# A change to a kernel

A Trainium2 kernel in Tile. Each change is traced through the code before it is run; then its result is given, and at the end why.

## The inputs

From the reference program:

~~~python
D_MODEL = 1024
BATCH = 1
SEQ = 512
DEPTH = 2
N_A = DEPTH // 2
N_B = DEPTH - N_A
POOL_WINDOWS = (2, 4, 8, 16)
POOL_GROUPS = len(POOL_WINDOWS)
GC = D_MODEL // POOL_GROUPS
N_HEADS = 16
HEAD_DIM = D_MODEL // N_HEADS
D_FF = 4 * D_MODEL
Q_BLOCK = 128
EPS = 1e-6
kernel_name = "yoco_pool_stickbreak_trunk"
_drawn_inputs = setup_inputs
def setup_inputs(seed: int = 0) -> dict:
    key = jax.random.key(seed)
    ks = jax.random.split(key, 16)
    D, HD = D_MODEL, N_HEADS * HEAD_DIM
    nrm = lambda k, shape, fan_in: jax.random.normal(k, shape, jnp.float32) * (fan_in ** -0.5)
    gain = lambda k, shape: 1.0 + 0.05 * jax.random.normal(k, shape, jnp.float32)
    return {
        "x": jax.random.normal(ks[0], (BATCH, SEQ, D), jnp.float32),
        "pool_w": nrm(ks[1], (N_A, POOL_GROUPS, GC, GC), GC),
        "pool_scale": 0.5 + jax.random.uniform(ks[2], (N_A, D), jnp.float32),
        "w_q": nrm(ks[3], (N_B, D, HD), D),
        "w_kv": nrm(ks[4], (D, 2 * HD), D),
        "kv_norm_g": gain(ks[5], (D,)),
        "w_o": nrm(ks[6], (N_B, HD, D), HD),
        "w_up": nrm(ks[7], (DEPTH, D, D_FF), D),
        "w_down": nrm(ks[8], (DEPTH, D_FF, D), D_FF),
        "mix_pre_g": gain(ks[9], (DEPTH, D)),
        "mix_post_g": gain(ks[10], (DEPTH, D)),
        "mlp_pre_g": gain(ks[11], (DEPTH, D)),
        "mlp_post_g": gain(ks[12], (DEPTH, D)),
    }
def setup_inputs(seed=0):
    import zlib
    import numpy as np
    out = dict(_drawn_inputs(seed))
    spreads = {}
    factors = {}
    for name, (base, spread) in spreads.items():
        noise = np.random.default_rng([zlib.crc32(name.encode()), seed]).standard_normal(out[name].shape)
        drawn = base * np.exp(spread * noise) if base else spread * noise
        out[name] = __import__('jax').numpy.asarray(drawn.astype(out[name].dtype))
    for name, factor in factors.items():
        out[name] = (out[name] * factor).astype(out[name].dtype)
    return out
~~~

## The kernel

This version passes the check below.

~~~python
from contextlib import ExitStack, nullcontext
from functools import partial
import numpy as np
import concourse.bass as bass
import concourse.tile as tile
from concourse import mybir
from concourse._compat import with_exitstack
F32 = mybir.dt.float32
F32R = mybir.dt.float32r
ACT = mybir.ActivationFunctionType
ALU = mybir.AluOpType
P = 128
D = 1024
S = 512
T = S // P
KC = D // P
FF = 4096
NJ = FF // P
GRP = 4
GROUPS = (2, 3, 3, 3, 3)
MOST = max(GROUPS)
HEADS = 16
HD = 64
PAIRS = HEADS // 2
WINDOWS = (2, 4, 8, 16)
EPS = 1e-6
TINY = 1e-24
TS = [slice(t * P, (t + 1) * P) for t in range(T)]
NS = [slice(0, 512), slice(512, 1024)]
SEG = {3: (0, 512), 2: (512, 384), 1: (896, 256), 0: (1152, 128)}
NSEG = 1280
MIX_ORDER = [
    (w[0], [int(w[1:])] if w[0] == "z" else [int(c) for c in w[1:]])
    for w in """z13 q00 q01 v0 r1 b0 q1 z3 p02 p00 v1 c02 e1 r0 c00 p01 b1 e0 p12 w0 c01 p10 c12 p11 c10 w1 m00 q2
    m01 c11 v2 s00 f10 f11 b2 q3 p21 g00 p22 s01 v3 g01 m11 c22 V0 b3 c21 f21 m10 a00 i0 g11 s11 k0 p32
    s10 p31 g10 m21 c32 c31 V1 a01 S00 f31 a11 p20 S01 a10 p30 S11 W0 m31 g21 S10 n00 c20 W1 c30 t00 f20
    n01 m20 s31 n10 h00 n11 i1 t01 l00 t11 s20 t10 f30 g31 m30 h10 k1 h01 h11 l01 s30 l10 s21 l11 i2 V3
    z6 u0 V2 g30 i3 a31 a21 S31 a30 S21 u1 g20 S30 a20 W3 S20 k2 n30 u2 W2 n31 n21 n20 t21 k3 t31 h21
    t30 h31 t20 l21 u3 h30 l31 h20 l30 l20""".split()
]
ATT_ORDER = [
    (w[0], int(w[1]), [int(c) for c in w[2:]])
    for w in """V001 K0 V02 P0 V03 S0 P1 T0 V101 S1 A0 P2 T1 V123 A1 S2 P3 T2 O00123 A2 S3 P4 V201 T3 A3
    S4 P5 T4 V223 S5 A4 P6 V301 T5 S6 A5 V323 P7 T6 E1""".split()
]
END_ORDER = [
    (w if w.startswith("d7") else w.rstrip("0123456789"), [int(c) for c in w if c.isdigit() and not w.startswith("d7")])
    for w in """D6 R0 R1 z1 z0 x01 z2 x00 x02 y02 sc0 A60 y01 y00 x11 oc60 A61 y11 x10 od60 E01 y10
    mu0 oc61 x12 E00 y12 od61 sc1 T00 hh6 T02 T01 ah00 O00 ah02 d7h ah01 O01 hl6 al02 F01 mu1 E11 ov01
    T11 al00 T10 ah11 al01 F11 ah10 al11 T12 A70 al10 ah12 d7l al12 ov00 A71 oc70 od70 O10 oc71 od71 F00
    ov10 hh7 O11 hl7 G01 ov11 G00 ev01 G11 ev00 s01 E10 ev11 s00 g01 s11 F10 V0 g00 G10 a01 O20 a00 S01
    ev10 S00 O21 ov20 s10 W0 g11 O30 V1 ov21 n01 g10 n00 t01 a11 t00 h01 O31 ov30 a10 S11 E20 ov31 i1
    l01 F20 S10 k1 G20 i0 W1 E21 ev20 R3 n11 k0 s20 F21 t11 h00 g20 G21 R2 E31 h11 l00 ev21 F31 n10 l11
    s21 t10 G31 h10 g21 V2 E30 ev31 a20 s31 F30 l10 S20 G30 a21 i2 u0 ev30 S21 k2 s30 W2 g31 V3 n20 g30
    u1 n21 a31 i3 a30 S31 k3 t20 S30 t21 h20 u2 W3 n31 l20 n30 h21 t31 t30 h31 l21 u3 h30 l31 l30""".split()
]
R_SCALE, R_MIX_POST0, R_MLP_PRE0, R_MLP_POST0, R_MIX_POST1, R_MLP_POST1 = range(6)
C_MIX_PRE0, C_KV, C_MIX_PRE1, C_MLP_PRE1 = range(4)
@with_exitstack
def trunk(ctx, tc, x, consts, grow, pw, wup, wdn, wq, wk, wv, wo, out):
    nc = tc.nc
    pool = lambda name, bufs=1, **kw: ctx.enter_context(tc.tile_pool(name=name, bufs=bufs, **kw))
    keep = pool("keep")
    work = pool("work")
    wts = pool("wts")
    psum = pool("psum", 8, space=bass.MemoryType.PSUM)
    dram = pool("dram", space=bass.MemoryType.DRAM)
    nc.scalar.preload_act_table_set("sigmoid_and_others")
    uid = [0]
    def name(s):
        uid[0] += 1
        return f"{s}{uid[0]}"
    def ps():
        return psum.tile([P, 512], F32, tag="ps", name=name("ps"))
    xt = [keep.tile([P, D], F32, tag=f"x{t}", name=f"x{t}") for t in range(T)]
    eye = keep.tile([P, P + 4 * KC], F32, tag="eye", name="eye")
    ident, gc = eye[:, :P], eye[:, P:]
    for n in NS:
        nc.sync.dma_start(xt[0][:, n], x[TS[0], n])
    mhalf = keep.tile([P, 1], F32, tag="mhalf", name="mhalf")
    nc.vector.memset(mhalf, -0.5)
    xn3 = work.tile([P, 3, D], F32, tag="xn3", name="xn3")
    turn = [0]
    def xn_tile():
        turn[0] += 1
        return xn3[:, turn[0] % 3]
    def spare_tile():
        return work.tile([P, D], F32, tag="spare", name=name("spare"))
    def gain_row(r, t=None):
        t = work.tile([P, D], F32, tag="grow", name=name("grow")) if t is None else t
        nc.sync.dma_start(t, grow[r : r + 1, :].broadcast_to((P, D)))
        return t
    behind, latest = {}, {}
    def weight(src, tiles, scaled=None):
        raw = wts.tile([P, D], F32, tag="raw", bufs=2, name=name("raw"))
        nc.sync.dma_start(raw, src)
        def later(engine):
            return tc.issue_after(behind[engine].ins) if engine in behind else nullcontext()
        if scaled is not None:
            with later("pool"):
                scaled(raw)
        hi, lo = tiles
        with later("act"):
            nc.scalar.copy(hi, raw)
        with later("dve"):
            nc.vector.tensor_tensor(out=lo, in0=raw, in1=hi.bitcast(F32), op=ALU.subtract)
        return hi, lo
    def gains(lo, n):
        def scaled(raw):
            for k in range(n):
                c = raw[:, k * D // n : (k + 1) * D // n]
                nc.scalar.mul(c, c, gc[:, lo + k : lo + k + 1])
        return scaled
    gate, queue, made, ahead, dn_pool, att_pool = [False], [], {}, 4, [None], [None]
    def want(key, src, scaled=None):
        queue.append((key, src, scaled))
    def place(k):
        if k[0] == "dn":
            return dn_pool[0].pop(0)
        if k == ("o", 6):
            both = att_pool[0].tile([P, 2, D], F32R, tag="v", bufs=2, name=name("w"))
        else:
            count[0] += 1
            fourth = k[0] in "vkqo" and count[0] % 4 == 0 or k[0] == "up" and k[2] == 1
            both = wts.tile([P, 2, D], F32R, tag="wx" if fourth else "w", bufs=1 if fourth else 3, name=name("w"))
        return [both[:, 0], both[:, 1]]
    apart, kept, going = [], {}, []
    def split_apart(mp):
        if going and going[0] is not None and going[0][1] == 3:
            k, _, raw, hi, _ = going.pop(0)
            kept[k] = dram.tile([2, P, D], F32, tag=f"kept{len(kept)}", name=name("kept"))
            for n, t in enumerate((hi.bitcast(F32), raw)):
                latest["sp"] = nc.sync.dma_start(kept[k][n], t)
        if apart:
            k, src, scaled = apart.pop(0)
            n = len(apart) % 5
            if n < 3:
                raw = mp.tile([P, D], F32, tag="apart", bufs=3, name=name("apart"))
            else:
                raw = spare_tile() if n == 3 else work.tile([P, D], F32, tag="grow", name=name("apart"))
            with tc.issue_after(latest["sp"].ins) if "sp" in latest else nullcontext():
                nc.sync.dma_start(raw, src)
            going.append([k, 0, raw, None, scaled])
        for x in going:
            k, n, raw, hi, scaled = x
            if n == 1:
                if scaled is not None:
                    scaled(raw)
            elif n == 2:
                hi = x[3] = apart_hi[0][:, len(kept) % 2]
                nc.scalar.copy(hi, raw)
                nc.vector.tensor_tensor(out=raw, in0=raw, in1=hi.bitcast(F32), op=ALU.subtract)
            x[1] += 1
    count, apart_hi = [0], [None]
    def make():
        k, src, scaled = queue.pop(0)
        if k in kept:
            made[k] = place(k)
            for n, t in enumerate(made[k]):
                latest["sp"] = nc.sync.dma_start(t.bitcast(F32), kept[k][n])
            return
        made[k] = weight(src, place(k), scaled)
    def fill(n=1):
        if gate[0]:
            behind.update(latest)
        for _ in range(n):
            if queue and len(made) < ahead and (queue[0][0][0] != "dn" or dn_pool[0]):
                make()
    def get(key):
        while key not in made:
            make()
        return made.pop(key)
    for l in range(2):
        if l == 1:
            n = len(queue)
            for what, i, part in ATT_ORDER:
                if what == "V" and 0 in part:
                    for h in range(2):
                        want(("v", i, h), wv[i, h], gains(C_KV * KC + 4 * h, 4))
                elif what == "P":
                    want(("k", i), wk[i], gains(C_KV * KC, KC))
                    want(("q", i), wq[i], gains(C_MIX_PRE1 * KC, KC))
                elif what == "O" or what == "E":
                    for c in range(2 * i, 2 * i + 2 if what == "O" else PAIRS):
                        want(("o", c), wo[c])
            apart.extend(x for x in queue[n:] if x[0] not in [("o", c) for c in range(2)])
            queue[n - GRP : n + GRP] = queue[n : n + GRP] + queue[n - GRP : n]
        for j in range(NJ):
            want(("up", l, j), wup[l, j])
        for j in range(NJ - GRP, NJ):
            want(("dn", l, j), wdn[l, j])
    def split(src, hi, lo):
        latest["act"] = nc.scalar.copy(hi, src)
        latest["dve"] = nc.vector.tensor_tensor(out=lo, in0=src, in1=hi.bitcast(F32), op=ALU.subtract)
    def square_sum(src, junk, st, col):
        latest["act"] = nc.scalar.activation(junk, src, ACT.Square, scale=D**-0.5, accum_out=st[:, col : col + 1])
    def total(st, col, eps, op=ALU.add):
        nc.gpsimd.tensor_scalar(
            out=st[:, col + 2 : col + 3], in0=st[:, col : col + 1], scalar1=st[:, col + 1 : col + 2],
            scalar2=eps, op0=ALU.add, op1=op,
        )
    def power(st, col):
        r = st[:, col + 3 : col + 4]
        latest["pool"] = nc.gpsimd.tensor_tensor(out=r, in0=st[:, col + 2 : col + 3], in1=mhalf, op=ALU.pow)
        return r
    def mm3(dst, ah, al, bh, bl, start, stop):
        nc.tensor.matmul(dst, ah, bh, start=start, stop=False)
        nc.tensor.matmul(dst, ah, bl, start=False, stop=False)
        nc.tensor.matmul(dst, al, bh, start=False, stop=stop)
    xnh = keep.tile([P, KC, S], F32R, tag="xnh", name="xnh")
    xnl = keep.tile([P, KC, S], F32R, tag="xnl", name="xnl")
    mlp_eps, normed_by, early = {}, {}, []
    class Update:
        def __init__(self, t, gpost, scaled, eps=EPS, gpre=None, final=False, xn=None, gcol=None):
            self.t, self.gpost, self.scaled, self.eps = t, gpost, scaled, eps
            self.gpre, self.gcol, self.final = gpre, gcol, final
            self.xn = xn_tile() if xn is None else xn
            self.st = keep.tile([P, 8], F32, tag=f"stat{t}", bufs=4, name=name("stat"))
            self.cuts = NS
            if final and t == T - 1:
                self.cuts, self.scaled = [NS[0], slice(512, 768), slice(768, 1024)], xn_tile()
        def squares_of(self, n, y):
            square_sum(y, self.xn[:, self.cuts[n]], self.st, (0, 1, 4)[n])
            if n == 1 and len(self.cuts) > 2:
                total(self.st, 0, self.eps)
        def product(self, n, y):
            cut = self.cuts[n]
            nc.vector.tensor_tensor(out=self.scaled[:, cut], in0=y, in1=self.gpost[:, cut], op=ALU.mult)
        def square(self, n, y):
            self.squares_of(n, y)
            self.product(n, y)
        def first_rstd(self):
            if len(self.cuts) == 2:
                total(self.st, 0, self.eps)
            else:
                both = self.st[:, 2:3]
                nc.gpsimd.tensor_tensor(out=both, in0=both, in1=self.st[:, 4:5], op=ALU.add)
            self.r = power(self.st, 0)
        def add_part(self, n):
            x, cut = xt[self.t], self.cuts[n]
            latest["dve"] = nc.vector.scalar_tensor_tensor(
                out=x[:, cut], in0=self.scaled[:, cut], scalar=self.r, in1=x[:, cut], op0=ALU.mult, op1=ALU.add
            )
        def squares_of_x(self, n):
            cut = self.cuts[n]
            square_sum(xt[self.t][:, cut], self.xn[:, cut], self.st, 4 + n)
        def add(self):
            self.first_rstd()
            for n, cut in enumerate(self.cuts):
                self.add_part(n)
                if self.final:
                    nc.sync.dma_start(out[TS[self.t], cut], xt[self.t][:, cut])
                else:
                    self.squares_of_x(n)
        def rstd(self):
            normed_by[self.t] = self
            if self.gpre is None and self.gcol is None:
                total(self.st, 4, EPS)
            else:
                total(self.st, 4, TINY, ALU.max)
            self.r = power(self.st, 4)
        def homogeneous_eps(self):
            m, q, r = self.st[:, 6:7], self.st[:, 0:1], self.r
            e = mlp_eps[self.t] = keep.tile([P, 1], F32, tag=f"eps{self.t}", bufs=2, name=name("eps"))
            nc.vector.tensor_scalar(out=q, in0=m, scalar1=EPS, scalar2=r, op0=ALU.add, op1=ALU.mult)
            nc.vector.tensor_scalar(out=q, in0=q, scalar1=r, scalar2=None, op0=ALU.mult)
            nc.vector.scalar_tensor_tensor(out=e, in0=q, scalar=EPS, in1=q, op0=ALU.mult, op1=ALU.mult)
        def norm_part(self, n):
            src, dst = xt[self.t][:, n], self.xn[:, n]
            if self.gpre is None:
                latest["act"] = nc.scalar.mul(dst, src, self.r)
            else:
                latest["dve"] = nc.vector.scalar_tensor_tensor(
                    out=dst, in0=src, scalar=self.r, in1=self.gpre[:, n], op0=ALU.mult, op1=ALU.mult
                )
        def norm(self):
            for n in NS:
                self.norm_part(n)
        def transposes(self, h):
            pt = ps()
            for c in range(4):
                k = 4 * h + c
                nc.tensor.transpose(pt[:, TS[c]], self.xn[:, k * P : (k + 1) * P], ident)
            return pt
        def parts(self, h, pt):
            ks = slice(4 * h, 4 * h + 4)
            return pt.rearrange("p (k c) -> p k c", k=4), xnh[:, ks, TS[self.t]], xnl[:, ks, TS[self.t]]
        def high(self, h, pt):
            v, hi, lo = self.parts(h, pt)
            if self.gcol is None:
                latest["act"] = nc.scalar.copy(hi, v)
                return
            for c in range(4):
                k = self.gcol + 4 * h + c
                latest["act"] = nc.scalar.mul(hi[:, c], v[:, c], gc[:, k : k + 1])
        def low(self, h, pt):
            v, hi, lo = self.parts(h, pt)
            if self.gcol is None:
                latest["dve"] = nc.vector.tensor_tensor(out=lo, in0=v, in1=hi.bitcast(F32), op=ALU.subtract)
                return
            for c in range(4):
                k = self.gcol + 4 * h + c
                latest["dve"] = nc.vector.scalar_tensor_tensor(
                    out=lo[:, c], in0=v[:, c], scalar=gc[:, k : k + 1], in1=hi[:, c].bitcast(F32),
                    op0=ALU.mult, op1=ALU.subtract,
                )
        def transpose(self):
            for h in range(2):
                pt = self.transposes(h)
                self.high(h, pt)
                self.low(h, pt)
    pending = {}
    def need(*tiles):
        for t in tiles:
            if t in pending:
                pending.pop(t).transpose()
    def contract(lhs, w, y, first, update=None, tiles=range(T), soon=False):
        last = len(lhs) - 1
        ups = {}
        for t in tiles:
            up = ups[t] = update(t, y[t]) if update is not None else None
            cuts = up.cuts if up is not None else NS
            pds = [ps()[:, : cut.stop - cut.start] for cut in cuts]
            def product(n, cs):
                for c in cs:
                    (lh, ll), (wh, wl) = lhs[c], w[c]
                    mm3(
                        pds[n], lh[:, TS[t]], ll[:, TS[t]], wh[:, cuts[n]], wl[:, cuts[n]],
                        c == 0, c == last,
                    )
            def evacuate(n):
                part = y[t][:, cuts[n]]
                if first:
                    nc.scalar.copy(part, pds[n])
                else:
                    nc.vector.tensor_tensor(out=part, in0=pds[n], in1=part, op=ALU.add)
                if up is not None:
                    up.square(n, part)
            normed = up is not None and not up.final
            if t == 0:
                product(0, range(last))
                product(1, range(last))
                product(0, [last])
            else:
                product(0, range(last + 1))
            if normed and t == T - 1 and not soon:
                ups[0].transpose()
            evacuate(0)
            if normed and t > 0:
                ups[t - 1].rstd()
                ups[t - 1].norm()
            if t == 0:
                product(1, [last])
            elif normed and t == T - 1:
                product(1, [0])
                ups[1].transpose()
                product(1, range(1, last + 1))
            else:
                product(1, range(last + 1))
                if normed and soon and t == 2:
                    ups[0].transpose()
            evacuate(1)
            for n in range(2, len(cuts)):
                product(n, range(last + 1))
                evacuate(n)
            if up is None:
                fill()
            else:
                up.add()
                if normed and t == T - 2:
                    behind.update(latest)
        if normed:
            ups[T - 1].rstd()
            ups[T - 1].norm()
            for t in (T - 2, T - 1):
                pending[t] = ups[t]
    def y_tiles():
        return [work.tile([P, D], F32, tag=f"y{t}", name=name(f"y{t}")) for t in range(T)]
    class Seven:
        PRODUCTS = (
            (0, "r11", "w11", 0, 0), (1, "s3", "t3", 1, 1), (0, "s2", "t2", 1, 0), (1, "r22", "t4", 1, 0),
            (0, "s1", "t1", 1, 1), (2, "r12", "w21", 0, 0), (0, "s4", "w22", 0, 1),
        )
        def __init__(self, l, first, n, mp):
            self.l, self.first, self.n, self.mp = l, first, n, mp
            self.banks, self.written, self.operands = {}, None, {}
        def load(self, second):
            n = self.n
            if second:
                w = self.w2 = xn3
            else:
                w = self.w1 = self.mp.tile([P, MOST, D], F32, tag="w1", name=name("w1"))
            src = wdn[self.l, self.first : self.first + 2 * n].rearrange("(n k) p d -> k p n d", k=2)
            nc.sync.dma_start(w[:, :n], src[1 if second else 0])
        def squares(self):
            self.r = self.mp.tile([P, 2, MOST, S], F32, tag="r", bufs=2, name=name("r"))
        def part(self, b):
            return self.r[:, b % 2, b // 2]
        def left(self, i):
            n, key = self.n, self.PRODUCTS[i][1]
            lo, hi = slice(0, S // 2), slice(S // 2, S)
            r11, r21, r12, r22 = (self.r[:, k, :n, h] for k in range(2) for h in (lo, hi))
            if i == 0:
                self.s1 = self.mp.tile([P, MOST, S // 2], F32, tag="s1", name=name("s1"))
            s1 = self.s1[:, :n]
            sub = lambda out, x, y, op=ALU.subtract: nc.vector.tensor_tensor(out=out, in0=x, in1=y, op=op)
            if key == "s3":
                sub(s1, r21, r22, ALU.add)
                sub(r21, r11, r21)
                sub(r11, s1, r11)
            elif key == "r22":
                sub(r11, r12, r11)
            src = {"r11": r11, "s3": r21, "s2": r11, "r22": r22, "s1": s1, "r12": r12, "s4": r11}[key]
            a = self.mp.tile([P, 2, MOST, S // 2], F32R, tag="a", bufs=2, name=name("a"))
            split(src, a[:, 0, :n], a[:, 1, :n])
            return a
        def right(self, i):
            n, key = self.n, self.PRODUCTS[i][2]
            w11, w12, w21, w22 = (w[:, :n, h] for w in (self.w1, self.w2) for h in NS)
            if i == 0:
                self.e = self.mp.tile([P, MOST, 512], F32, tag="e", name=name("e"))
            e = self.e[:, :n]
            combine = lambda out, x, y, op=ALU.subtract: nc.vector.tensor_tensor(out=out, in0=x, in1=y, op=op)
            if key == "t3":
                combine(e, w22, w12)
            elif key == "t2":
                combine(e, e, w11, ALU.add)
            elif key == "t4":
                combine(e, w21, e)
            elif key == "t1":
                combine(w12, w12, w11)
            src = {"w11": w11, "t3": e, "t2": e, "t4": e, "t1": w12, "w21": w21, "w22": w22}[key]
            w = self.mp.tile([P, 2, MOST, 512], F32R, tag="w", bufs=2, name=name("w"))
            split(src, w[:, 0, :n], w[:, 1, :n])
            return w
        def make(self, i):
            self.operands[i] = self.left(i), self.right(i)
        def product(self, i, y, first):
            a, w = self.operands.pop(i)
            at, _, _, tokens, half = self.PRODUCTS[i]
            start = at not in self.banks
            if start:
                self.banks[at] = [ps(), ps()]
            for t, bank in enumerate(self.banks[at]):
                for q in range(self.n):
                    for k, (x, z) in enumerate(((0, 0), (0, 1), (1, 0))):
                        nc.tensor.matmul(
                            bank, a[:, x, q, TS[t]], w[:, z, q], start=start and q == 0 and k == 0,
                            stop=q == self.n - 1 and k == 2, skip_group_check=True,
                        )
                part = y[2 * tokens + t][:, NS[half]]
                if first and (tokens, half, t) not in first:
                    nc.scalar.copy(part, bank)
                    first.add((tokens, half, t))
                else:
                    nc.vector.tensor_tensor(out=part, in0=bank, in1=part, op=ALU.add)
    def mlp(l, mp, update):
        gate[0] = False
        y = y_tiles()
        firsts = [2 * sum(GROUPS[:g]) for g in range(len(GROUPS))]
        plain = 2 * sum(GROUPS)
        groups = [Seven(l, firsts[g], n, mp) for g, n in enumerate(GROUPS)]
        steps = [n for n in range(1, 34)] if l == 0 else []
        squares = []
        written = {None}
        def up(j, pu=None):
            if pu is None:
                pu = ps()
                up_block(pu, get(("up", l, j)), slice(0, S))
            if j < plain:
                g = max(g for g, f in enumerate(firsts) if f <= j)
                r = groups[g].part(j - firsts[g])
            else:
                r = mp.tile([P, S], F32, tag="rp", name=name("rp"))
            nc.scalar.activation(r, pu, ACT.Relu)
            nc.scalar.activation(r, r, ACT.Square)
            if j >= plain:
                if j < plain + 3:
                    if j == plain:
                        squares.append(mp.tile([P, 3, 2, S], F32R, tag="r", bufs=2, name=name("sq")))
                    a = squares[0][:, j - plain]
                else:
                    a = work.tile([P, 2, S], F32R, tag="spare", name=name("sq"))
                split(r, a[:, 0], a[:, 1])
                squares.append((a[:, 0], a[:, 1]))
        entering = dict(normed_by)
        groups[0].load(0)
        groups[0].squares()
        if l == 0:
            apart_hi[0] = wts.tile([P, 2, D], F32R, tag="wx", name=name("wx"))
        need(0, 1)
        n0 = 2 * GROUPS[0]
        first = early[:]
        while len(first) < n0:
            first.append((ps(), get(("up", l, len(first)))))
        for j, (pu, w) in enumerate(first):
            if j == n0 - 1:
                need(2, 3)
                groups[0].load(1)
            if j >= len(early):
                up_block(pu, w, slice(0, S // 2))
        early.clear()
        for j, (pu, w) in enumerate(first):
            up_block(pu, w, slice(S // 2, S))
            up(j, pu)
            fill()
        with tc.issue_after(latest["act"].ins), tc.issue_after(latest["dve"].ins):
            for i in range(2):
                groups[0].make(i)
        for g, group in enumerate(groups):
            coming = groups[g + 1] if g + 1 < len(groups) else None
            if coming:
                coming.squares()
            ups = list(range(firsts[g + 1], firsts[g + 1] + 2 * GROUPS[g + 1]) if coming else range(plain, NJ))
            if g == 0:
                up(ups.pop(0))
                fill()
            else:
                with tc.issue_after(latest["dve"].ins):
                    while entering:
                        entering.popitem()[1].homogeneous_eps()
            for i in range(7):
                group.product(i, y, written if g == 0 else None)
                if 7 * g + i in steps:
                    with tc.issue_after(latest["act"].ins), tc.issue_after(latest["dve"].ins):
                        split_apart(mp)
                if ups:
                    up(ups.pop(0))
                if i + 2 < 7:
                    group.make(i + 2)
                    if i + 2 == 4 and coming:
                        coming.load(0)
                    if i + 2 == 6 and coming:
                        coming.load(1)
                elif coming:
                    coming.make(i + 2 - 7)
                elif i == 5:
                    piece = lambda tag, k, bufs=1: mp.tile([P, k, D], F32R, tag=tag, bufs=bufs, name=name("dn"))
                    w, e, x = piece("w1", 3), piece("e", 1), piece("w", 3, 2)
                    c, d = (piece("apart", 1, 3)[:, 0] for _ in range(2))
                    dn_pool[0] = [[w[:, 0], w[:, 1]], [w[:, 2], e[:, 0]], [c, d], [x[:, 0], x[:, 1]]]
                if l == 0:
                    behind.update(latest)
                fill()
        assert not apart and not going
        gpost = gain_row((R_MLP_POST0, R_MLP_POST1)[l])
        count[0] = 0
        w = [get(("dn", l, j)) for j in range(plain, NJ)]
        dn_pool[0] = None
        fill(ahead)
        with tc.manual_schedule(engines={mybir.EngineType.PE}):
            contract(squares[1:], w, y, False, lambda t, y: update(t, y, gpost))
    def up_block(pu, w, cols):
        wh = w[0].rearrange("p (k c) -> p k c", k=KC)
        wl = w[1].rearrange("p (k c) -> p k c", k=KC)
        for k in range(KC):
            nc.tensor.matmul(pu[:, cols], wh[:, k, :], xnh[:, k, cols], start=k == 0, stop=False)
            nc.tensor.matmul(pu[:, cols], wh[:, k, :], xnl[:, k, cols], start=False, stop=False)
            nc.tensor.matmul(pu[:, cols], wl[:, k, :], xnh[:, k, cols], start=False, stop=k == KC - 1)
    with tc.tile_pool(name="mix0", bufs=1, reuse_waits="tile") as mp:
        warm = mp.tile([P, 512], mybir.dt.bfloat16, tag="warm", name="warm")
        nc.gpsimd.memset(warm, 0.0)
        BW = P + max(WINDOWS)
        bands = [mp.tile([P, 4 * BW], F32, tag=f"band{i}", name=f"band{i}") for i in range(2)]
        row = mp.tile([P, D], F32, tag="row", name="row")
        nc.vector.memset(row, 0.0)
        ones = mp.tile([P, P], F32, tag="ones", name="ones")
        nc.gpsimd.memset(ones, 1.0)
        nc.sync.dma_start(row[:1], grow[R_SCALE : R_SCALE + 1, :])
        at = P + 4 * KC
        nc.sync.dma_start(bands[0], consts[:, at : at + 4 * BW])
        nc.sync.dma_start(xt[1], x[TS[1], :])
        nc.sync.dma_start(eye, consts[:, :at])
        wpool = [mp.tile([P, D], F32, tag=f"pw{i}", name=f"pw{i}") for i in range(2)]
        nc.sync.dma_start(wpool[0], pw[0])
        nc.sync.dma_start(bands[1], consts[:, at + 4 * BW :])
        nc.sync.dma_start(wpool[1], pw[1])
        nc.sync.dma_start(xt[2], x[TS[2], :])
        nc.sync.dma_start(xt[3], x[TS[3], :])
        gpost = gain_row(R_MIX_POST0)
        gpre0 = gain_row(R_MLP_PRE0, spare_tile())
        scale = mp.tile([P, D], F32, tag="scale", name="scale")
        junk = mp.tile([P, D], F32, tag="junk", name="junk")
        pwarm = ps()
        left, stats, ups, ys, own = {}, {}, {}, {}, {}
        BLOCKS = [range(0, 3), range(3, 6), range(6, 8)]
        def busy(n):
            for _ in range(n):
                nc.tensor.matmul(pwarm, warm[:, :P], warm, start=True, stop=True)
        def scale_row(n):
            left["r", n] = ps()
            nc.tensor.matmul(left["r", n], ones, row[:, NS[n]], start=True, stop=True)
        def scale_copy(n):
            nc.scalar.copy(scale[:, NS[n]], left.pop(("r", n)))
        def linear(i):
            for b in range(4):
                k, g = C_MIX_PRE0 * KC + 4 * i + b, 2 * i + b // 2
                w = wpool[i][:, b * 256 : (b + 1) * 256]
                nc.vector.scalar_tensor_tensor(
                    out=w, in0=w, scalar=gc[:, k : k + 1], in1=scale[:, g * 256 : (g + 1) * 256],
                    op0=ALU.mult, op1=ALU.mult,
                )
        def first_squares(t, n=None):
            if t not in stats:
                stats[t] = keep.tile([P, 8], F32, tag=f"stat{t}", bufs=4, name=name("stat"))
            if n is None:
                nc.vector.memset(stats[t][:, 1:2], 0.0)
                square_sum(xt[t], junk, stats[t], 0)
            else:
                square_sum(xt[t][:, NS[n]], junk[:, NS[n]], stats[t], n)
        def first_norm(t):
            total(stats[t], 0, EPS)
            left["v", t] = power(stats[t], 0)
        def band(t):
            own[t] = mp.tile([P, 4 * BW], F32, tag=f"own{t}", name=f"own{t}")
            nc.vector.tensor_scalar(
                out=own[t], in0=bands[min(t, 1)], scalar1=left.pop(("v", t)), scalar2=None, op0=ALU.mult
            )
        def pooled(t, i):
            left["p", t, i] = ps()
            for c, cb in enumerate(BLOCKS[i]):
                g = cb // 2
                nc.tensor.matmul(
                    left["p", t, i][:, c * BW : (c + 1) * BW], xt[t][:, cb * P : (cb + 1) * P],
                    own[t][:, g * BW : (g + 1) * BW], start=True, stop=True,
                )
        def copied(t, i):
            if t not in ys:
                ys[t] = mp.tile([P, KC, BW], F32, tag=f"y{t}", name=f"y{t}")
            b = BLOCKS[i]
            n = len(b) * BW
            nc.scalar.copy(
                ys[t][:, b[0] : b[-1] + 1].rearrange("p k c -> p (k c)"), left.pop(("p", t, i))[:, :n]
            )
        def reached(t, h):
            b = slice(4 * h, 4 * h + 4)
            first = ys[t][:, b, : max(WINDOWS)]
            nc.vector.tensor_tensor(out=first, in0=first, in1=ys[t - 1][:, b, P:], op=ALU.add)
        def mixed(t, h):
            if t not in ups:
                xn = mp.tile([P, D], F32, tag="xn", name="xn") if t == T - 1 else None
                ups[t] = Update(t, gpost, mp.tile([P, D], F32, tag=f"m{t}", name=f"m{t}"), gpre=gpre0, xn=xn)
            pm = left["m", t, h] = ps()
            for g in (2 * h, 2 * h + 1):
                o = pm[:, (g % 2) * 256 : (g % 2) * 256 + 256]
                for k in range(2):
                    ws = slice(((g % 2) * 2 + k) * 256, ((g % 2) * 2 + k) * 256 + 256)
                    nc.tensor.matmul(o, ys[t][:, 2 * g + k, :P], wpool[h][:, ws], start=k == 0, stop=k == 1)
        def transposes(t, h):
            left["t", t, h] = ups[t].transposes(h)
        def load_up(j):
            k, src, _ = queue.pop(0)
            assert k == ("up", 0, j)
            if j < 2:
                raw = wts.tile([P, D], F32, tag="raw", bufs=2, name=name("raw"))
            else:
                raw = mp.tile([P, D], F32, tag=f"raw{j}", name=name("raw"))
            nc.sync.dma_start(raw, src)
            left["L", j] = raw, place(k)
        def high_up(j):
            raw, (hi, lo) = left["L", j]
            latest["act"] = nc.scalar.copy(hi, raw)
        def low_up(j):
            raw, (hi, lo) = left["L", j]
            latest["dve"] = nc.vector.tensor_tensor(out=lo, in0=raw, in1=hi.bitcast(F32), op=ALU.subtract)
        def half_up(j):
            early.append((ps(), left.pop(("L", j))[1]))
            up_block(*early[j], slice(0, S // 2))
        steps = {
            "z": busy, "r": scale_row, "e": scale_copy, "w": linear, "q": first_squares, "v": first_norm,
            "b": band, "p": pooled, "c": copied, "f": reached, "m": mixed,
            "s": lambda t, h: ups[t].squares_of(h, left["m", t, h]),
            "g": lambda t, h: ups[t].product(h, left["m", t, h]),
            "V": lambda t: ups[t].first_rstd(), "a": lambda t, h: ups[t].add_part(h),
            "S": lambda t, h: ups[t].squares_of_x(h), "W": lambda t: ups[t].rstd(),
            "n": lambda t, h: ups[t].norm_part(NS[h]), "t": transposes,
            "h": lambda t, h: ups[t].high(h, left["t", t, h]), "l": lambda t, h: ups[t].low(h, left["t", t, h]),
            "i": high_up, "k": low_up, "u": half_up,
        }
        for j in range(GRP):
            load_up(j)
        on = mybir.EngineType
        with tc.manual_schedule(engines={on.PE, on.Activation, on.DVE, on.Pool}):
            for step, which in MIX_ORDER:
                steps[step](*which)
    with tc.tile_pool(name="mlp0", bufs=1, reuse_waits="tile") as mp:
        mlp(0, mp, lambda t, y, gpost: Update(t, gpost, y, mlp_eps[t]))
    with tc.tile_pool(name="att", bufs=1, reuse_waits="tile") as ap:
        att_pool[0] = ap
        def values(u, part):
            if u not in vs:
                w = [get(("v", u, h)) for h in range(2)]
                vs[u] = w, ap.tile([P, T, 4, 2, HD], F32R, tag="v", bufs=2, name=name("v"))
            w, v = vs[u]
            for s in part:
                need(s)
                pv = ps()
                for k in range(KC):
                    c = slice((k % 4) * 256, (k % 4) * 256 + 256)
                    mm3(
                        pv[:, :256], xnh[:, k, TS[s]], xnl[:, k, TS[s]],
                        w[k // 4][0][:, c], w[k // 4][1][:, c], k == 0, k == KC - 1,
                    )
                pv4 = pv[:, :256].rearrange("p (h d) -> p h d", h=4)
                nc.scalar.copy(v[:, s, :, 0, :], pv4)
                nc.vector.tensor_tensor(
                    out=v[:, s, :, 1, :], in0=pv4, in1=v[:, s, :, 0, :].bitcast(F32), op=ALU.subtract
                )
        started = {}
        def start(key):
            need(0, 1)
            started[key] = ps(), get(key)
            up_block(*started[key], slice(0, S // 2))
        def project(key):
            need(*range(T))
            if key in started:
                pq, w = started.pop(key)
                up_block(pq, w, slice(S // 2, S))
            else:
                pq = ps()
                up_block(pq, get(key), slice(0, S))
            return pq
        def qk_tile(tag):
            return ap.tile([P, S], F32R, tag=tag, name=name(tag))
        half = [slice(0, HD), slice(HD, P)]
        def queries_keys(p):
            both = []
            for what in "kq":
                src = project((what, p))
                hi, lo = qk_tile(f"{what}h"), qk_tile(f"{what}l")
                latest["act"] = nc.scalar.copy(hi, src)
                latest["dve"] = nc.vector.tensor_tensor(out=lo, in0=src, in1=hi.bitcast(F32), op=ALU.subtract)
                both.append((hi, lo))
                fill()
            return both
        begin = ap.tile([P, NSEG], mybir.dt.bfloat16, tag="begin", name="begin")
        nc.gpsimd.memset(begin, 0.0)
        us = [ap.tile([P, NSEG + 1], F32, tag=f"u{a}", name=f"u{a}") for a in range(2)]
        for lo, n in SEG.values():
            c = min(n - P, 1)
            d = begin[:, lo + n - P - c : lo + n]
            nc.gpsimd.affine_select(
                out=d, in_=d, pattern=[[-1, P + c]], base=c - 1, channel_multiplier=1,
                compare_op=ALU.not_equal, fill=1.0,
            )
        for at in [lo for lo, n in SEG.values()] + [NSEG]:
            for u in us:
                nc.gpsimd.memset(u[:, at : at + 1], 0.0)
        class Head:
            SCORES = (((3,), 0), ((2,), 512), ((1, 0), 896))
            TURNS = ((0,), (1, 3), (2,))
            def __init__(self, qk, p, a):
                self.qk, self.p, self.a, self.u = qk, p, a, us[a]
                self.pz, self.pt, self.parts, self.to = {}, {}, {}, {}
            def against(self, b):
                tiles, at = self.SCORES[b]
                o = 0
                for i in tiles:
                    n = SEG[i][1]
                    nc.scalar.activation(
                        self.u[:, at + o + 1 : at + o + n], self.pz[b][:, o + 1 : o + n], ACT.Sigmoid, scale=-0.125
                    )
                    o += n
            def for_(self, b):
                if b not in self.to:
                    if not self.to:
                        self.w = ap.tile([P, NSEG], F32, tag="w", bufs=2, name=name("w"))
                    self.to[b] = True
                tiles, at = self.SCORES[b]
                n = sum(SEG[i][1] for i in tiles)
                nc.scalar.activation(self.w[:, at : at + n], self.pz[b][:, :n], ACT.Sigmoid, scale=0.125)
            def scan(self):
                self.e = ap.tile([P, NSEG], F32, tag="e", name=name("e"))
                nc.vector.tensor_tensor_scan(
                    out=self.e[:, ::-1], data0=self.u[:, 1:][:, ::-1], data1=begin[:, ::-1],
                    initial=0.0, op0=ALU.mult, op1=ALU.max,
                )
            def weigh(self):
                nc.vector.tensor_tensor(out=self.w, in0=self.w, in1=self.e, op=ALU.mult)
            def turn(self, b):
                pt = ps()
                c = 0
                n = sum(T - s for s in self.TURNS[b]) * P
                hi, lo = (
                    ap.tile([P, n], F32R, tag=f"{x}{n}", bufs=4 if n == S else 2, name=name(x)) for x in ("ah", "al")
                )
                for s in self.TURNS[b]:
                    self.parts[s] = hi, lo, c
                    for i in range(s, T):
                        at = SEG[i][0] + s * P
                        nc.tensor.transpose(pt[:, c : c + P], self.w[:, at : at + P], ident)
                        c += P
                self.pt[b] = pt[:, :n], hi, lo
            def high(self, b):
                src, hi, lo = self.pt[b]
                latest["act"] = nc.scalar.copy(hi, src)
            def low(self, b):
                src, hi, lo = self.pt[b]
                latest["dve"] = nc.vector.tensor_tensor(out=lo, in0=src, in1=hi.bitcast(F32), op=ALU.subtract)
            def products(self, v):
                po = self.po = ps()
                for s in range(T):
                    c = self.parts[s][2]
                    for n in range(2):
                        nc.tensor.matmul(
                            po[:, s * P :], v[:, s, (2 * self.p + self.a) % 4].rearrange("p a d -> p (a d)"),
                            self.parts[s][n][:, c : c + S - s * P],
                            start=n == 0 and s == 0, stop=n == 1 and s == T - 1,
                        )
            def out_low(self, o):
                nc.scalar.copy(o[half[self.a], :], self.po[half[1], :])
            def out(self, o):
                own = half[self.a]
                nc.vector.tensor_tensor(out=o[own, :], in0=self.po[half[0], :], in1=o[own, :], op=ALU.add)
        def scores(hs, b):
            (kh, kl), (qh, ql) = hs[0].qk
            for x in hs:
                x.pz[b] = ps()
            o = 0
            for i in Head.SCORES[b][0]:
                n = SEG[i][1]
                for m, (x, y) in enumerate(((qh, kh), (qh, kl), (ql, kh))):
                    for h in hs:
                        own = half[h.a]
                        nc.tensor.matmul(
                            h.pz[b][:, o : o + n], x[own, TS[i]], y[own, :n], start=m == 0, stop=m == 2,
                        )
                o += n
        def weights(p):
            hs = [Head(qk[p], p, a) for a in range(2)]
            for b in range(3):
                scores(hs, b)
            for x in hs:
                for b in range(3):
                    x.against(b)
                    x.for_(b)
                x.scan()
                x.weigh()
            return hs
        def transposed(hs):
            for x in hs:
                for b in range(3):
                    x.turn(b)
                    x.high(b)
                    x.low(b)
        def pair_tile(p):
            if p < PAIRS - 1:
                both = ap.tile([P, D], F32R, tag="ohl", bufs=5, name=name("ohl"))
            else:
                both = ap.tile([P, NSEG], F32R, tag="e", name=name("ohl"))[:, :D]
            return both[:, NS[0]], both[:, NS[1]]
        def o_tile():
            return ap.tile([P, S], F32, tag="o", name=name("o"))
        def mix_pair(p, v):
            o = o_tile()
            for x in heads[p]:
                x.products(v)
                x.out_low(o)
                x.out(o)
            os[p] = pair_tile(p)
            split(o, *os[p])
        vs, os, wos, y = {}, {}, {}, y_tiles()
        def out_proj(u, tiles):
            if u not in wos:
                wos[u] = [get(("o", 2 * u + c)) for c in range(2)]
            contract([os[2 * u + c] for c in range(2)], wos[u], y, u == 0, None, tiles)
        def end():
            p, last = PAIRS - 2, PAIRS - 1
            heads[last] = [Head(qk[last], last, a) for a in range(2)]
            w = {c: get(("o", c)) for c in range(2, 6)}
            bank, o, ups, up = {}, {}, {}, {}
            def projected(key, t, n, pairs, first, stop):
                if first:
                    bank[key, t, n] = ps()
                dst = bank[key, t, n]
                for c in pairs:
                    (lh, ll), (wh, wl) = os[c], w[c]
                    mm3(
                        dst, lh[:, TS[t]], ll[:, TS[t]], wh[:, NS[n]], wl[:, NS[n]],
                        first and c == pairs[0], stop and c == pairs[-1],
                    )
            def added(key, t, n):
                part = y[t][:, NS[n]]
                nc.vector.tensor_tensor(out=part, in0=bank.pop((key, t, n)), in1=part, op=ALU.add)
            def update(t):
                if t not in ups:
                    ups[t] = Update(t, gpost1, y[t], gcol=C_MLP_PRE1 * KC)
                return ups[t]
            def products(q, a):
                heads[q][a].products(vs[q // 2][1])
            def out_low(q, a):
                if q not in o:
                    o[q] = o_tile()
                heads[q][a].out_low(o[q])
            def high(q):
                os[q] = pair_tile(q)
                latest["act"] = nc.scalar.copy(os[q][0], o[q])
            def low(q):
                latest["dve"] = nc.vector.tensor_tensor(
                    out=os[q][1], in0=o[q], in1=os[q][0].bitcast(F32), op=ALU.subtract
                )
            def transposes(t, h):
                bank["t", t, h] = ups[t].transposes(h)
            def taken(*key):
                return queue.pop([k for k, _, _ in queue].index(key))
            def load_out(c, parts):
                if c not in w:
                    taken("o", c)
                    w[c] = [None, None] if c == 7 else place(("o", c))
                for n in parts:
                    if c == 7:
                        w[c][n] = ap.tile([P, NSEG], F32R, tag="w", bufs=2, name=name("w"))[:, :D]
                    nc.sync.dma_start(w[c][n].bitcast(F32), kept["o", c][n])
            def load_up(j):
                src = taken("up", 1, j)[1]
                up[j] = wts.tile([P, D], F32, tag="raw", bufs=2, name=name("raw"))
                nc.sync.dma_start(up[j], src)
            def high_up(j):
                up[j] = up[j], place(("up", 1, j))
                latest["act"] = nc.scalar.copy(up[j][1][0], up[j][0])
            def low_up(j):
                raw, (hi, lo) = up[j]
                latest["dve"] = nc.vector.tensor_tensor(out=lo, in0=raw, in1=hi.bitcast(F32), op=ALU.subtract)
            def half_up(j):
                early.append((ps(), up[j][1]))
                up_block(*early[j], slice(0, S // 2))
            last_heads = heads[last]
            steps = {
                "z": lambda b: scores(last_heads, b), "x": lambda a, b: last_heads[a].against(b),
                "y": lambda a, b: last_heads[a].for_(b), "sc": lambda a: last_heads[a].scan(),
                "mu": lambda a: last_heads[a].weigh(), "T": lambda a, b: last_heads[a].turn(b),
                "ah": lambda a, b: last_heads[a].high(b), "al": lambda a, b: last_heads[a].low(b),
                "A": products, "oc": out_low, "od": lambda q, a: heads[q][a].out(o[q]), "hh": high, "hl": low,
                "O": lambda t, n: projected("O", t, n, (2, 3), True, True), "ov": lambda t, n: added("O", t, n),
                "E": lambda t, n: projected("E", t, n, (4, 5), True, False),
                "F": lambda t, n: projected("E", t, n, (6,), False, False),
                "G": lambda t, n: projected("E", t, n, (7,), False, True), "ev": lambda t, n: added("E", t, n),
                "s": lambda t, n: update(t).squares_of(n, y[t][:, NS[n]]),
                "g": lambda t, n: ups[t].product(n, y[t][:, NS[n]]),
                "V": lambda t: ups[t].first_rstd(), "a": lambda t, n: ups[t].add_part(n),
                "S": lambda t, n: ups[t].squares_of_x(n), "W": lambda t: ups[t].rstd(),
                "n": lambda t, n: ups[t].norm_part(NS[n]), "t": transposes,
                "h": lambda t, n: ups[t].high(n, bank["t", t, n]), "l": lambda t, n: ups[t].low(n, bank["t", t, n]),
                "D": lambda c: load_out(c, range(2)), "d7h": lambda: load_out(7, [0]),
                "d7l": lambda: load_out(7, [1]), "R": load_up, "i": high_up, "k": low_up, "u": half_up,
            }
            on = mybir.EngineType
            with tc.manual_schedule(engines={on.PE, on.Activation, on.DVE, on.Pool, on.SP}):
                for step, which in END_ORDER:
                    steps[step](*which)
        def until(key):
            while key not in made:
                make()
        qk, heads = {}, {}
        for what, i, part in ATT_ORDER:
            if what == "V":
                values(i, part)
            elif what == "K":
                start(("k", i))
            elif what == "P":
                qk[i] = queries_keys(i)
                if i == PAIRS - 1:
                    until(("o", 5))
            elif what == "S":
                gate[0] = True
                heads[i] = weights(i)
                fill()
            elif what == "T":
                transposed(heads[i])
                behind.update(latest)
            elif what == "A":
                mix_pair(i, vs[i // 2][1])
            elif what == "O" and part:
                out_proj(i, part)
                if i == 0:
                    with tc.issue_after(latest["sp"].ins):
                        gpost1 = gain_row(R_MIX_POST1)
            elif what == "E":
                end()
    with tc.tile_pool(name="mlp1", bufs=1, reuse_waits="tile") as mp:
        mlp(1, mp, lambda t, y, gpost: Update(t, gpost, y, mlp_eps[t], final=True))
def constants(gains):
    s, t = np.arange(P)[:, None], np.arange(P)[None, :]
    eye = (s == t).astype(np.float32)
    first, later = [], []
    for w in WINDOWS:
        inside = ((s <= t) & (s > t - w)).astype(np.float32)
        before = ((s - P > t - w).astype(np.float32) / np.float32(w))[:, : max(WINDOWS)]
        first.extend((inside / np.minimum(t + 1, w).astype(np.float32) - eye, before))
        later.extend((inside / np.float32(w) - eye, before))
    return np.concatenate([eye, gains, *first, *later], axis=1).astype(np.float32)
def kernel(x, pool_w, pool_scale, w_q, w_kv, kv_norm_g, w_o, w_up, w_down,
           mix_pre_g, mix_post_g, mlp_pre_g, mlp_post_g):
    import concourse.bacc as bacc
    from concourse.bass_utils import run_bass_kernel_spmd
    a = {k: np.asarray(v) for k, v in locals().items() if not k.startswith(("bacc", "run"))}
    col = lambda g: g.reshape(KC, P).T
    blocks = lambda w, n: w.reshape(KC, P, -1, n).transpose(2, 1, 0, 3)
    wv = blocks(a["w_kv"][:, D:], 256).reshape(4, P, 2, D).transpose(0, 2, 1, 3)
    arrays = {
        "x": a["x"][0],
        "consts": constants(
            np.concatenate([col(a["mix_pre_g"][0]), col(a["kv_norm_g"]), col(a["mix_pre_g"][1]),
             col(a["mlp_pre_g"][1])], 1)
        ),
        "grow": np.stack([
            a["pool_scale"][0], a["mix_post_g"][0], a["mlp_pre_g"][0], a["mlp_post_g"][0],
            a["mix_post_g"][1], a["mlp_post_g"][1],
        ]),
        "pw": a["pool_w"][0].reshape(2, 4, P, 256).transpose(0, 2, 1, 3).reshape(2, P, D),
        "wup": np.stack([blocks(w, P).reshape(NJ, P, D) for w in a["w_up"]]),
        "wdn": a["w_down"].reshape(2, NJ, P, D),
        "wq": blocks(a["w_q"][0], P).reshape(PAIRS, P, D),
        "wk": blocks(a["w_kv"][:, :D], P).reshape(PAIRS, P, D),
        "wv": wv,
        "wo": a["w_o"][0].reshape(PAIRS, P, D),
    }
    nc = bacc.Bacc("TRN2", target_bir_lowering=False, num_devices=1, dynamic_dma_scratch_size=256)
    given, args = {}, []
    for key, v in arrays.items():
        v = np.ascontiguousarray(v)
        given[f"in_{key}"] = v
        args.append(nc.dram_tensor(f"in_{key}", v.shape, mybir.dt.from_np(v.dtype), kind="ExternalInput").ap())
    args.append(nc.dram_tensor("out_0", (S, D), F32, kind="ExternalOutput").ap())
    with tile.TileContext(nc, schedule_with_timeline_sim=True) as tc:
        trunk(tc, *args)
    r = run_bass_kernel_spmd(nc, [given], core_ids=[0])
    return np.asarray(r.results[0]["out_0"]).reshape(1, S, D)
~~~

## The check

Each version is built for the chip and then run in the instruction-level simulator with its race detector on. The run must end, and the outputs must be finite and agree with the reference within bounds. A version can fail by a data race, a semaphore race, a deadlock, NaN or inf, wrong values, a read of memory that it has not written, or a refusal by the build. The simulator fills memory that was never written with NaN and refuses most reads of bytes that still belong to an earlier tile. Tile gives a tile its slot at its first write; tiles of one tag take their slots in the order in which the code first writes them, while other ready work may be reordered; a deadlock over slots is found when the kernel is built.

## Change 1, to the kernel above

~~~diff
--- before.py
+++ after.py
@@ -40,8 +40,8 @@
 ]
 ATT_ORDER = [
     (w[0], int(w[1]), [int(c) for c in w[2:]])
-    for w in """V001 K0 V02 P0 V03 S0 P1 T0 V101 S1 A0 P2 T1 V123 A1 S2 P3 T2 O00123 A2 S3 P4 V201 T3 A3
-    S4 P5 T4 V223 S5 A4 P6 V301 T5 S6 A5 V323 P7 T6 E1""".split()
+    for w in """V001 K0 V02 P0 V03 S0 P1 V10 T0 V11 S1 A0 P2 T1 V12 A1 V13 S2 P3 T2 O00123 A2 S3 P4 V201 T3 A3
+    S4 P5 V22 T4 V23 S5 A4 P6 V301 T5 S6 A5 V323 P7 T6 E1""".split()
 ]
 END_ORDER = [
     (w if w.startswith("d7") else w.rstrip("0123456789"), [int(c) for c in w if c.isdigit() and not w.startswith("d7")])
@@ -833,9 +833,13 @@
             for x in hs:
                 for b in range(3):
                     x.against(b)
+            hs[0].scan()
+            for x in hs:
+                for b in range(3):
                     x.for_(b)
-                x.scan()
-                x.weigh()
+            hs[0].weigh()
+            hs[1].scan()
+            hs[1].weigh()
             return hs
         def transposed(hs):
             for x in hs:
~~~

### Trace

1. The hunks:
   - `ATT_ORDER`, first line: `V101` becomes `V10` (before `T0`) and `V11`; `V123` becomes `V12` and `V13`, with `A1` between. This touches tag `v`, the v weights in tags `w`/`wx`, and `ps` banks.
   - `ATT_ORDER`, second line: `V223` becomes `V22` (before `T4`) and `V23` (after it). Same buffers.
   - `weights`: both heads' `against` come first, then `scan` of head 0, both heads' `for_`, `weigh` 0, `scan` 1, `weigh` 1. This touches `us`, `pz`, and tags `w` and `e` of pool `att`.

2. Do the new words parse and leave the load queue alone? `V10` gives ("V", 1, [0]), `V13` gives ("V", 1, [3]). Loads are queued at `if what == "V" and 0 in part`, so V1 is queued once, at `V10`. Between the old and new place stands only `T0`, which queues nothing. `V22` and `V23` hold no 0. The queue, `apart` and the `kept` order are identical, so `assert not apart and not going` is not disturbed.

3. Is each part of the values written before it is read? `products` reads `v[:, s, ...]` for every s.
   - vs[1] is first read at `A2`; parts 0, 1, 2, 3 come at `V10`, `V11`, `V12`, `V13`, all earlier.
   - vs[2] is first read at `A4`; `V201`, `V22`, `V23` precede it in `V22 T4 V23 S5 A4`.
   - `A1` reads vs[0] because `vs[i // 2]` is 0, and vs[0] was complete at `V03`.

   The transposed inputs are all present: `need(*range(T))` ran in `P0`, so `need(s)` finds nothing pending.

4. Can `v` slots run out? `bufs=2`: v0 at `V001`, v1 now at `V10`, both free. v2 at `V201` takes v0's slot, last read by `A1`, which is earlier. v3 at `V301` waits for `A3`, also earlier. The ("o", 6) tile still comes after v3. No cycle.

5. Can holding V1's weights past `A1` lock the weight slots? After `count[0] = 0` the order is v00, v01, k0 in `w`, q0 in `wx`; k1, q1, v10 in `w`, v11 in `wx`; k2, q2, o0 in `w`, o1 in `wx`.
   - At `V10`, v10 needs one released `w` and v11 needs q0's `wx`; `P0`, `V03` and `P1` release them beforehand.
   - o1 needs v11's slot, freed by `V13`. Work still standing before that is `T1`, `V12`, `A1`. `A1` reads os-independent data: pair 1's transposed weights, vs[0], tag `o` and a fresh `ohl` slot of five. None of it reads o0 or o1, whose first use is `O00123`, after `V13`.
   - Nor does `P2` need them; k2 and q2 precede o0 in the queue.

   The `issue_after` edges go to instructions already traced (`behind.update(latest)`), and `values` sets none of `latest`. For vs[2], `P5` stands before `V22` already, and `T4` needs no weight. No cycle closes here.

6. The `weights` body, first pair: `scores` takes six `ps` banks (three per head) of eight. `against` on h0 writes us[0] columns, on h1 us[1]; `us[a]` is a separate tile per head, so h1's write cannot spoil `scan` of h0. The segment-start zeros stay, since `against` starts at `at + o + 1`. `begin` is unchanged.

7. Does `weigh` find its operands? `for_` creates `self.w` on its first b and fills columns 0–511, 512–895, 896–1279, all of NSEG. `hs[0].scan()` creates `self.e`; `hs[0].weigh()` follows both. Head 1: `for_`, then `scan`, then `weigh`.

8. Tag `e` has one slot: e of h1 is first written by `hs[1].scan()`, after `hs[0].weigh()`, the last reader of e of h0. With both scans first and VectorE held to the written order this would have locked; the printed order does not. Tag `w` has two slots, both wanted before `weigh` 0. For S1 the previous two are released by `T0`, for S2 by `T1`, for S5 by `T4`, each earlier in the list.

9. PSUM: the six score banks are freed by `for_`, which needs only a `w` slot and `pz`, no scan and no further bank. `V10` takes its bank before `T0`'s six turns; its product waits only on weights settled in step 5. `V22` takes its bank after `P5`'s two; S4's banks drain through `for_`, whose `w` slots `T3` released. Where groups share a bank tile, each is stopped before the next starts, so no `start` flag clears another live group's bits.

10. Engines: no new instruction form appears. `scan`, `weigh` and the Sigmoid calls keep operands and shapes; each lands in the same engine and memory. ScalarE is a strict FIFO by the Trainium skill's PSUM page, and running six `against` before six `for_` asks nothing of VectorE between them. Cross-engine reads are Tile dependencies: `scan` after `against`, `weigh` after `for_`. `end()` uses its own list and is untouched.

11. No fault was found. The riskiest access is the second `scan` into the single `e` slot, closed by `hs[0].weigh()` standing before `hs[1].scan()`; next is the longer hold of v11's slot, closed by `A1` using no o weight. The arithmetic is the same, so the forecast is a pass, with a small remainder for slot locks.

Verdict before the run: it passes the check (chance of passing: 91 in 100).

### Result

The version passed the check. It also gave the right result on a Trainium2 chip.

## Why change 1 passed

A near version deadlocked:

~~~text
DeadlockException: Deadlock detected!
Tile w446_3765 (needed by I-3766, InstDMACopy from kernel.py::160) is waiting for a slot of tag 'wx' of pool 'wts' (bufs=1); all of that tag's slots are held by w398_3483.
Tile w490_3991 (needed by I-3992, InstDMACopy from kernel.py::160) is waiting for a slot of tag 'w' of pool 'wts' (bufs=3); all of that tag's slots are held by w394_3451, w480_3923, w485_3957.
If the tiles on a line above must be live at the same time, raise bufs= for their tag or give some of them another tag.
  line 1029, in kernel: with tile.TileContext(nc, schedule_with_timeline_sim=True) as tc:
~~~

From that version to this one:

~~~diff
--- before.py
+++ after.py
@@ -41,5 +41,5 @@
 ATT_ORDER = [
     (w[0], int(w[1]), [int(c) for c in w[2:]])
-    for w in """V001 K0 V02 P0 V03 S0 P1 V10 T0 V11 S1 A0 P2 T1 V12 A1 S2 P3 V13 T2 O00123 A2 S3 P4 V201 T3 A3
+    for w in """V001 K0 V02 P0 V03 S0 P1 V10 T0 V11 S1 A0 P2 T1 V12 A1 V13 S2 P3 T2 O00123 A2 S3 P4 V201 T3 A3
     S4 P5 V22 T4 V23 S5 A4 P6 V301 T5 S6 A5 V323 P7 T6 E1""".split()
 ]
~~~

The riskiest place is how long V1's weights stay held. Loads are queued in `ATT_ORDER` order and every fourth `vkqo` weight goes to tag `wx` (`bufs=1`). Counting v00 as 1: v10 is 7 (`w`), v11 is 8 (`wx`), k2, q2, k3 are 9 to 11 (`w`), and q3 is 12 (`wx`). So q3 needs v11's slot, and `P3` needs q3. In this version `A1 V13 S2 P3` puts the last reader of v11 ahead of `P3`.

The near version wrote `P3 V13`. Its message fits the count: `w398_3483` holds `wx` (v11, named four `name()` calls after v10, `w394_3451`) and `w446_3765` waits for it (q3, named 48 calls after v11). `V13` could not slip ahead: its `ps` bank, by the rule that tiles of one tag are first written in code order, comes after the bank of `P3`'s q product, which waits for q3. The second line follows: v10 (`w394_3451`), o0 (`w480_3923`) and o1 (`w485_3957`) hold the three `w` slots while k4 (`w490_3991`) waits.

V2 escapes this. v20, v21 and k5 are 17 to 19, all in `w`, and q5 takes `wx` after q4; `V23` stands before `P6`, so k6 and q6 (21 and 22, also in `w`) get slots.

The rule comes from the code's slot counts, the stated first-write order and the message. The result includes a correct run on the chip.

The trace in hindsight. Step 5 decided it and looked at the right slot with the wrong claimant.
- Step 5, "k2, q2, o0 in `w`, o1 in `wx`": `P3` is listed before `O00123`, so the four are k2, q2, k3 in `w` and q3 in `wx`.
- Step 5, "o1 needs v11's slot": q3 needs it, and its first use is `P3`, not `O00123`.
- Step 11, "closed by `A1` using no o weight": the closing fact is `V13` before `P3`.
- Step 5, "After `count[0] = 0` the order is v00": v00, v01, k0 and q0 are placed by `fill()` in the last group of `mlp(0, ...)`, before the reset, as 33 to 36; k1 is the first after it. The tags come out the same, because 32 is a multiple of four.

By step 5's reasoning, which set the limit at `O00123`, the near version would also have passed. Step 8's "this would have locked" about both scans first is a guess, not run. The pass settles the lock doubts for this order.

To carry over. When a reordering lengthens the use of a weight in a one-slot tag, number the loads in queue order to find the next tile of that tag, and check that the old tile's last reader stands before that tile's first user.
